# A change to a kernel

A Trainium2 kernel in raw Bass. Each change is traced through the code before it is run; then its result is given, and at the end why.

## The inputs

From the reference program:

~~~python
D_MODEL = 1024
BATCH = 1
SEQ = 512
DEPTH = 1
HEAD_DIM = 64
NSA_HEADS = 8
NSA_KV_GROUPS = 2
SWA_HEADS = 8
SWA_KV_GROUPS = 2
FOX_HEADS = 8
MIX_WIDTH = 8 * HEAD_DIM
N_BRANCH = 3
Q_BLOCK = 128
CMP_LEN = 32
CMP_STRIDE = 16
CMP_HIDDEN = 256
SLC_LEN = 64
SLC_TOPK = 8
NSA_WINDOW = 256
SWA_WINDOW = 128
N_BUCKETS = 32
MAX_DISTANCE = 128
D_FF = 256 * ((8 * D_MODEL // 3 + 255) // 256)
CONV_WIDTH = 3
RMS_EPS = 1e-6
NEG_INF = -1e30
FORCE_SCORE = 1e9
N_QK_GAINS = 6
KV_A = NSA_KV_GROUPS * HEAD_DIM
KV_B = SWA_KV_GROUPS * HEAD_DIM
IN_SPLITS = (
    ('a_q', NSA_HEADS * HEAD_DIM), ('a_kc', KV_A), ('a_vc', KV_A), ('a_ks', KV_A), ('a_vs', KV_A),
    ('a_kw', KV_A), ('a_vw', KV_A), ('a_gate', NSA_HEADS * 3),
    ('b_q', SWA_HEADS * HEAD_DIM), ('b_k', KV_B), ('b_v', KV_B),
    ('c_q', FOX_HEADS * HEAD_DIM), ('c_k', FOX_HEADS * HEAD_DIM), ('c_v', FOX_HEADS * HEAD_DIM),
    ('c_f', FOX_HEADS),
    ('merge', N_BRANCH * D_MODEL),
)
DEPTH_2 = 2
def setup_inputs(seed=0):
    out = dict(first_inputs(seed))
    for name, value in second_inputs(seed + 1).items():
        if name != "x":
            out[name + "_2"] = value
    return out
def setup_inputs(seed=0):
    import zlib
    import numpy as np
    out = dict(_drawn_inputs(seed))
    spreads = {}
    factors = {'qk_gain': 2.922,
     'sinks': 7.727,
     'conv_b': 3.78,
     'b_ada_2': 2.752,
     'q_scale_2': 8.0,
     'k_scale_2': 8.0,
     'sgu_ln_g_2': 25.069,
     'sgu_ln_b_2': 25.059,
     'b_spatial_2': 25.528,
     'w_branch_a_2': 3.224}
    for name, (base, spread) in spreads.items():
        noise = np.random.default_rng([zlib.crc32(name.encode()), seed]).standard_normal(out[name].shape)
        drawn = base * np.exp(spread * noise) if base else spread * noise
        out[name] = jnp.asarray(drawn.astype(out[name].dtype))
    for name, factor in factors.items():
        out[name] = (out[name] * factor).astype(out[name].dtype)
    return out
~~~

## The kernel

This version passes the check below. Parts that the changes do not touch are left out, as marked.

~~~python
from contextlib import ExitStack
import numpy as np
import concourse.bass as bass
from concourse import mybir
F32 = mybir.dt.float32
R32 = mybir.dt.float32r
ACT = mybir.ActivationFunctionType
ALU = mybir.AluOpType
AX = mybir.AxisListType
P = 128
T = 512
TT = T // P
D = 1024
DK = D // P
HD = 64
# ... lines 16 to 19 left out
FT = F_HID // P
FH = FT // 2
N_CMP = 31
# ... lines 23 to 34 left out
NORM_W = 4 * MAX_NORMED + MAX_NORMED * P
# ... lines 36 to 41 left out
    ident = np.eye(P, dtype=np.float32)
    block = ((p // HD) == (c // HD)).astype(np.float32)
# ... lines 44 to 50 left out
    square = np.concatenate([ident, block, win, causal, seen, foxsel], axis=1).astype(np.float32)
# ... lines 52 to 75 left out
    before = (np.arange(P)[:, None] < np.arange(P)[None, :]).astype(np.float32)
# ... lines 77 to 85 left out
    norm = np.zeros((P, NORM_W), np.float32)
# ... lines 87 to 91 left out
CST_W = 897 + H
# ... lines 93 to 99 left out
class Program:
    def __init__(self, nc, dram):
        self.nc, self.dram, self.previous, self.stages = nc, dram, None, 0
    def sb(self, ctx, name, shape, dtype=F32):
        return ctx.enter_context(self.nc.sbuf_tensor(f"{name}_{self.stages}", shape, dtype))
    def ps(self, ctx, name, shape):
        return ctx.enter_context(self.nc.psum_tensor(f"{name}_{self.stages}", shape, F32))
    def stage(self, *names, pool_dma=()):
        return Stage(self, names, pool_dma)
# ... lines 109 to 114 left out
        self.prog, self.names, self.pool_dma = prog, names + pool_dma, pool_dma
# ... lines 116 to 120 left out
        self.block = nc.Block()
        block = self.block.__enter__()
        before = self.prog.previous
        if before is not None and before.sems:
            @block.sync
            def _(sp):
                for name, sem in zip(before.names, before.sems):
                    if name not in before.pool_dma:
                        sp.sem_clear(sem)
        if before is not None and before.pool_dma:
            @block.gpsimd
            def _(pool):
                for name, sem in zip(before.names, before.sems):
                    if name in before.pool_dma:
                        pool.dma_reset(range(sem.num, sem.num + 1))
                        pool.sem_clear(sem)
# ... lines 137 to 158 left out
    def slot(self, c, k, n, at=0):
# ... lines 160 to 173 left out
    SEMS = ("hi_ready", "lo_ready", "piece_used")
    BUFFERS = 3
    def __init__(self, prog, ctx, ring, pieces):
        self.ring, self.pieces = ring, pieces
# ... lines 178 to 182 left out
    def round(self, act, s, i):
        chunk, view, leaves = self.pieces[i]
        self.ring.wait(act, chunk)
        if i >= self.BUFFERS:
            act.wait_ge(s["piece_used"], i - self.BUFFERS + 1)
        act.copy(self.like(view, self.hi[:, i % self.BUFFERS, :, :]), view).then_inc(s["hi_ready"], 1)
    def rest(self, dve, s, i):
        chunk, view, leaves = self.pieces[i]
        dve.wait_ge(s["hi_ready"], i + 1)
        hi, lo = [self.like(view, x[:, i % self.BUFFERS, :, :]) for x in (self.hi, self.lo)]
        dve.tensor_tensor(lo, view, hi.bitcast(F32), ALU.subtract).then_inc(s["lo_ready"], 1)
        if leaves:
            dve.wait_ge(s["lo_ready"], i + 1)
            dve.sem_inc(self.ring.used, 1)
# ... lines 197 to 207 left out
        self.prog, self.cond, self.first, self.end = prog, cond, first, end
# ... lines 209 to 211 left out
        self.bank = prog.ps(ctx, "ada_sums", [P, 4 * (end - first)])
# ... lines 213 to 254 left out
            def _(pe):
                self.sum_columns(pe, self.all_rows)
# ... lines 257 to 268 left out
            def _(sp):
                for sem in self.loaded + [self.row, self.summed]:
                    sp.sem_clear(sem)
def split_pair(prog, ctx):
    return [prog.sb(ctx, name, [P, DK, T], R32) for name in ("h_hi", "h_lo")]
# ... lines 274 to 276 left out
        def _(act):
            for k in range(src.shape[1]):
                act.copy(hi[:, k, :], src[:, k, :]).then_inc(s["hi_ready"], 1)
        @block.vector
        def _(dve):
            for k in range(src.shape[1]):
                dve.wait_ge(s["hi_ready"], k + 1)
                dve.tensor_tensor(lo[:, k, :], src[:, k, :], hi[:, k, :].bitcast(F32), ALU.subtract)
def rows(w, k=DK):
    return w.rearrange("(k p) n -> p k n", p=P)
def vectors(prog, ring, groups, also=()):
# ... lines 288 to 290 left out
        bank = prog.ps(ctx, "lines_turned", [P, len(groups), P])
# ... lines 292 to 304 left out
            def _(pe):
                pe.wait_ge(s["loaded"], 16 * sum(len(views) for dst, views in groups))
                for i, (dst, views) in enumerate(groups):
                    n = dst.shape[-1]
                    last = pe.transpose(bank[:, i, 0:n], lines[0:n, i, :], prog.ident[0:n, 0:n])
                last.then_inc(s["turned"], 1)
            @block.vector
            def _(dve):
                dve.wait_ge(s["turned"], 1)
                for i, (dst, views) in enumerate(groups):
                    dve.tensor_copy(dst, bank[:, i, 0:dst.shape[-1]])
# ... lines 316 to 321 left out
        sq = prog.sb(ctx, "squares", [P, 2, T])
        root = prog.sb(ctx, "root", [P, T])
        rstd = prog.sb(ctx, "rstd", [P, T])
# ... lines 325 to 336 left out
            def _(pe):
                for k in range(DK):
                    pe.wait_ge(s["squared"], k + 1)
                    pe.matmul(total[:, :], prog.ones[:, :], sq[:, k % 2, :], start=(k == 0),
                              stop=(k == DK - 1)).then_inc(s["summed"], 1)
            @block.vector
            def _(dve):
                dve.wait_ge(s["root_ready"], 1)
                dve.reciprocal(rstd[:, :], root[:, :]).then_inc(s["rstd_ready"], 1)
                dve.wait_ge(s["rstd_ready"], 1)
                for k in range(DK):
                    dve.scalar_tensor_tensor(out=dst[:, k, :], in0=src[:, k, :], scalar=gain[:, k:k + 1],
                                             in1=rstd[:, :], op0=ALU.mult, op1=ALU.mult)
def transpose_tiles(prog, jobs, pieces=1):
# ... lines 351 to 358 left out
            def _(pe):
                for j, (sources, dst) in enumerate(jobs):
                    if j >= 4:
                        pe.wait_ge(s["emptied_dve"] if j % 2 == 0 else s["emptied_act"], (j - 4) // 2 + 1)
                    for i, src in enumerate(sources):
                        last = pe.transpose(banks[:, j % 4, i * P:(i + 1) * P], src, prog.ident[:, :])
                    last.then_inc(s["turned"], 1)
            @block.vector
            def _(dve):
                for j in range(0, len(jobs), 2):
                    dve.wait_ge(s["turned"], j + 1)
                    dve.tensor_copy(jobs[j][1], bank(j)).then_inc(s["emptied_dve"], 1)
            @block.scalar
            def _(act):
                for j in range(1, len(jobs), 2):
                    act.wait_ge(s["turned"], j + 1)
                    act.copy(jobs[j][1], bank(j)).then_inc(s["emptied_act"], 1)
# ... lines 376 to 380 left out
        last = 0
        for n, (j, x, gain) in enumerate(normed):
# ... lines 383 to 391 left out
def project_heads(prog, ring, tiles, h, end, normed, turned, tables=(), forget=None, sinks=None):
    nc, d = prog.nc, prog.dram
    h_hi, h_lo = h
    n_rows = 2 * MAX_NORMED
    with ExitStack() as ctx:
        sq = prog.sb(ctx, "squares", [P, 2, T])
        root = prog.sb(ctx, "root", [n_rows, T])
        rstd = prog.sb(ctx, "rstd", [n_rows, T])
# ... lines 400 to 403 left out
        spread = prog.ps(ctx, "spread", [P, 2, T])
        pieces = []
# ... lines 406 to 408 left out
        split = Split(prog, ctx, ring, pieces)
# ... lines 410 to 431 left out
                def _(pool):
                    forget.clear_rows(pool, s)
# ... lines 434 to 437 left out
                def sum_squares(n):
                    pe.wait_ge(s["squared"], n + 1)
                    first = n_rows - 2 - 2 * n
                    pe.matmul(total[:, :], gather[:, first:first + n_rows], sq[:, n % 2, :], start=(n == 0),
                              stop=(n == len(normed) - 1)).then_inc(s["summed"], 1)
# ... lines 443 to 481 left out
                def square(n):
                    j, x, gain = normed[n]
                    act.wait_ge(s["emptied_dve"] if j % 2 == 0 else s["emptied_act"], j // 2 + 1)
                    if n >= 2:
                        act.wait_ge(s["summed"], n - 1)
                    act.activation(sq[:, n % 2, :], x, ACT.Square).then_inc(s["squared"], 1)
# ... lines 488 to 547 left out
        self.prog, self.tables, self.group, self.order = prog, tables, group, order
# ... lines 549 to 593 left out
class Forget:
    SEMS = ("bias_loaded", "logs_ready", "rows_clear", "rows_step")
    def __init__(self, prog, ctx, f, left, right):
        self.prog, self.f, self.left, self.right = prog, f, left, right
# ... lines 598 to 620 left out
    def rows(self, dve, s, step):
        work, left, right, minus, prog = self.work, self.left, self.right, self.minus, self.prog
        if step == 0:
            dve.wait_ge(s["logs_ready"], 4)
            dve.wait_ge(s["rows_clear"], 2)
            dve.scalar_tensor_tensor(out=work[:, 2, :], in0=work[:, 0, :], scalar=0.0, in1=work[:, 1, :], op0=ALU.min,
                                     op1=ALU.subtract).then_inc(s["rows_step"], 1)
# ... lines 628 to 634 left out
        elif step in (3, 4):
            base = HD * (step - 3)
            lo, hi = slice(base, base + H), slice(base + 32, base + 32 + H)
            dve.wait_ge(s["rows_step"], step)
# ... lines 639 to 649 left out
def attention(prog, units, oT):
    nc = prog.nc
    with ExitStack() as ctx:
# ... lines 653 to 661 left out
        with prog.stage("scores_ready", "logits_ready", "probs_ready", "scaled", "turned_ready", "probsT_ready",
# ... lines 663 to 710 left out
            def _(act):
                def exponentials(u):
# ... lines 713 to 718 left out
                    act.activation(prob[:, u % 6, 0:x["n"]], prob[:, u % 6, 0:x["n"]], ACT.Exp,
                                   bias=low[:, u % 8:u % 8 + 1], scale=-1.0,
# ... lines 721 to 735 left out
            def _(dve):
                link = Chain(s["dve_step"], dve)
                def logits(u):
# ... lines 739 to 743 left out
                    bias = prog.zeros[:, 0:x["n"]] if x["bias"] is None else x["bias"]
# ... lines 745 to 747 left out
                def scale(u):
# ... lines 749 to 759 left out
                    else:
                        dve.tensor_scalar(probs, probs, a, x["factor"], ALU.mult, ALU.mult).then_inc(s["scaled"], 1)
                def empty(p):
                    m = units[2 * p]["tile"][0]
                    dve.wait_ge(s["summed_ready"], 2 * p + 2)
                    dve.tensor_copy(oT[:, m, :], summed[:, m % 2, :]).then_inc(s["out_ready"], 1)
# ... lines 766 to 774 left out
def unit(q, k, n, v, tile, opens, closes, bias=None, extra=None, sink=None, minus_sink=None, factor=None, first=True,
         last=True):
    return dict(q=q, k=k, n=n, v=v, tile=tile, opens=opens, closes=closes, bias=bias, extra=extra, sink=sink,
                minus_sink=minus_sink, factor=factor, first=first, last=last)
def half(h):
    return slice(HD * (h % 2), HD * (h % 2) + HD)
def first_chunks(d):
# ... lines 782 to 789 left out
        at, listed = 0, []
# ... lines 791 to 812 left out
    for part in range(2):
# ... lines 814 to 816 left out
        for m in range(DK // 2):
            add(f"w_down_{part}", wd[:, part * FH:(part + 1) * FH, m * 256:(m + 1) * 256])
    return chunks, out
def first_block(prog, xT, mod, late):
    nc, d = prog.nc, prog.dram
    chunks, at = first_chunks(d)
    with ExitStack() as ctx:
        ada_small = prog.sb(ctx, "ada_small", [P, 6 * DK * LAYERS + DK])
        pos = late[:, 0:32].rearrange("p (w l) -> p w l", w=2)
        cond = ada_small[:, 6 * DK * LAYERS:6 * DK * LAYERS + DK]
        ring = Ring(prog, ctx, chunks, 3, 32 * P)
        small = prog.sb(ctx, "small", [P, 6 + 2 * DK + 4 * FT])
        at_norm, at_taps = 6, 6 + 2 * DK
        gains = small[:, 0:6]
# ... lines 831 to 836 stand in the diff
            heads = mixers.enter_context(ExitStack())
            prog.gather = prog.sb(heads, "gather", [P, NORM_W])
            prog.zeros = prog.sb(heads, "zeros", [P, T])
            x_tok = oT[:, 0:2, :, :].rearrange("p a b n -> p (a b n)").rearrange("p (t n) -> p t n", t=TT)
            with prog.stage("loaded") as (block, s):
                @block.sync
                def _(sp):
                    for t in range(TT):
                        sp.dma_start(x_tok[:, t, :], d["x"][0, t * P:(t + 1) * P, :]).then_inc(s["loaded"], 16)
                    sp.dma_start(prog.gather[:, :], d["cst_norm"]).then_inc(s["loaded"], 16)
                    sp.wait_ge(s["loaded"], 16 * TT + 16)
                @block.gpsimd
                def _(pool):
                    pool.memset(prog.zeros[:, :], 0.0)
# ... lines 851 to 867 left out
                def _(dve):
                    for g in (0, 2, 4):
                        dve.tensor_scalar(gains[:, g:g + 1], gains[:, g:g + 1], HD ** -0.5, None, ALU.mult)
                    for l in range(LAYERS):
                        q_scale = late[:, 32 + l * SMALL + 4 * DK:32 + l * SMALL + 4 * DK + 1]
                        dve.tensor_scalar(q_scale, q_scale, HD ** -0.5, None, ALU.mult)
                @block.scalar
                def _(act):
                    act.activation(cond, cond, ACT.Silu)
            transpose_tiles(prog, [([x_tok[:, t, m * P:(m + 1) * P] for t in range(TT)], xT[:, m, :])
                                   for m in range(DK)])
            with ExitStack() as whole:
                hT = prog.sb(whole, "hT", [P, DK, T])
                norm_model(prog, xT, norm_mix, hT)
                split_tiles(prog, hT, *h)
            with ExitStack() as biased:
                tables_b = prog.sb(biased, "tables_b", [P, H, 256])
                mixer_a(prog, ring, at, h, oT, gains, pos, tables_b)
                mixer_b(prog, ring, at, h, oT, gains, tables_b)
            mixer_c(prog, ring, at, h, oT, gains)
            heads.close()
            with ExitStack() as merged:
# ... lines 890 to 906 stand in the diff
            def _(sp):
                ring.clear(sp)
WHOLE = slice(0, T)
def feature_tiles(ring, chunk, stride, start, dst):
    w = ring.slot(chunk, DK, stride)
    return [(chunk, w[:, :, start + i * P:start + (i + 1) * P], [(ALL, WHOLE, dst[:, i, :])])
            for i in range(dst.shape[1])]
def twin_tiles(ring, chunk, stride, start, dst, shifted=False):
    w = ring.slot(chunk, DK, stride)
    parts = []
    for g in range(2):
        parts.append((half(g), WHOLE, dst[LEFT, g, :]))
# ... lines 919 to 923 left out
def mixer_a(prog, ring, at, h, oT, gains, pos, tables_b):
    nc, d = prog.nc, prog.dram
    with ExitStack() as ctx:
# ... lines 927 to 953 left out
        for m in range(H // 2):
            for t in range(TT):
                tile = (m, slice(t * P, (t + 1) * P))
                for branch in range(3):
                    for h in (2 * m, 2 * m + 1):
# ... lines 959 to 963 left out
                        if branch == 0:
                            n = (t + 1) * P
                            units.append(unit(query, kT[side, 0, g, 0:n], n,
                                              [(P, v_tok[:, j, g * HD:(g + 1) * HD]) for j in range(t + 1)], tile,
                                              bias=tables[:, h, T - n:T], factor=gate, **ends))
                        elif branch == 1:
                            j0 = max(0, t - 2)
                            n = (t + 1 - j0) * P
                            units.append(unit(query, kT[side, 1, g, j0 * P:j0 * P + n], n,
                                              [(P, w_tok[:, j, g * HD:(g + 1) * HD]) for j in range(j0, t + 1)], tile,
                                              bias=near[:, h, :] if t >= 2 else tables[:, h, T - n:T], factor=gate,
                                              **ends))
                        else:
                            n = 7 + 8 * t
                            first = 415 - P * t
                            units.append(unit(query, kcT[side, g, 0:n], n, [(n, vc[0:n, g, :])], tile,
                                              bias=tables[:, h, first:first + 16 * (n - 1) + 1:16],
                                              factor=factors[:, h:h + 1] if t == 0 else gate, **ends))
        attention(prog, units, oT[:, 0, :, :])
def compress(prog, ring, at, cT, kcT, vc, pos, gain, tables, near, w_tok, factors):
    nc, d = prog.nc, prog.dram
    with ExitStack() as ctx:
# ... lines 986 to 992 left out
        sq = prog.sb(ctx, "squares", [P, 2 * N_CMP])
        root = prog.sb(ctx, "root", [n_rows, 2 * N_CMP])
        rstd = prog.sb(ctx, "rstd", [n_rows, 2 * N_CMP])
        total = prog.ps(ctx, "total", [P, T])
        with prog.stage("loaded", "window_ready", "hidden_ready", "gelu_ready", "keys_made", "out_ready", "keys_ready",
                        "squared", "summed", "root_ready", "rstd_ready", "spread_ready") as (block, s):
            @block.sync
            def _(sp):
                for which in range(2):
                    sp.dma_start(w2[:, which, :, :], rows(d["cmp_w2"][0, which], 2)).then_inc(s["loaded"], 16)
                ring.run_ahead(sp, at["cmp_w1"] + 2)
            @block.tensor
            def _(pe):
# ... lines 1006 to 1026 left out
                pe.wait_ge(s["squared"], 1)
# ... lines 1028 to 1038 left out
                pe.matmul(total[:, 0:2 * N_CMP], prog.gather[0:n_rows, 2 * n_rows:2 * n_rows + P], rstd[:, :], start=True,
                          stop=True).then_inc(s["spread_ready"], 1)
            @block.vector
            def _(dve):
# ... lines 1043 to 1058 left out
                dve.wait_ge(s["root_ready"], 1)
                dve.reciprocal(rstd[:, :], root[:, :]).then_inc(s["rstd_ready"], 1)
                dve.wait_ge(s["spread_ready"], 1)
# ... lines 1062 to 1066 left out
            def _(act):
# ... lines 1068 to 1074 left out
                act.activation(sq[:, :], keys, ACT.Square).then_inc(s["squared"], 1)
                act.wait_ge(s["summed"], 1)
                act.activation(root[:, :], total[0:n_rows, 0:2 * N_CMP], ACT.Sqrt, bias=prog.eps[0:n_rows, 0:1],
                               scale=1.0 / HD).then_inc(s["root_ready"], 1)
# ... lines 1079 to 1138 left out
def merge_branches(prog, ring, c0, h, oT, y, n_branch, ada=None):
    nc = prog.nc
    n = n_branch * DK
    h_hi, h_lo = h
    y_hi, y_lo = y
    with ExitStack() as ctx:
# ... lines 1145 to 1147 left out
        whole = [oT[:, m // 4, m % 4, :] for m in range(DK)]
        last_unit = (n_branch - 1) * DK
        gate = prog.sb(ctx, "gate", [P, T])
        gate_ps = prog.ps(ctx, "gate_ps", [P, 2, T])
        branch_ps = prog.ps(ctx, "branch_ps", [P, 2, T])
        pieces = []
# ... lines 1154 to 1157 left out
        split = Split(prog, ctx, ring, pieces)
        with prog.stage(*Split.SEMS, "o_rounded", "o_split", "gate_ready", "part_ready", "added",
                        "y_rounded") as (block, s):
            @block.sync
            def _(sp):
                ring.run_ahead(sp, c0 + n)
# ... lines 1164 to 1180 left out
            def _(act):
                def round_branch(b, k):
                    act.copy(o_hi[b][:, k, :], oT[:, b, k, :]).then_inc(s["o_rounded"], 1)
                def sigmoid(i):
                    act.wait_ge(s["piece_used"], 3 * i + 2)
                    if i >= 1:
                        act.wait_ge(s["part_ready"], i)
                    act.activation(gate[:, :], gate_ps[:, i % 2, :], ACT.Sigmoid).then_inc(s["gate_ready"], 1)
                def round_y(m):
                    act.wait_ge(s["part_ready"], last_unit + m + 1)
                    act.copy(y_hi[:, m, :], whole[m]).then_inc(s["y_rounded"], 1)
# ... lines 1192 to 1213 left out
            def _(dve):
                def rest_of_branch(b, k):
                    dve.wait_ge(s["o_rounded"], 4 * b + k + 1)
                    dve.tensor_tensor(o_lo[b][:, k, :], oT[:, b, k, :], o_hi[b][:, k, :].bitcast(F32),
                                      ALU.subtract).then_inc(s["o_split"], 1)
                def weigh(i):
# ... lines 1220 to 1222 left out
                    dve.wait_ge(s["piece_used"], 3 * i + 3)
# ... lines 1224 to 1226 left out
                    dve.tensor_tensor(gate[:, :], branch_ps[:, i % 2, :], gate[:, :], ALU.mult).then_inc(s["added"], 1)
                    dve.wait_ge(s["added"], i - DK + 1)
# ... lines 1229 to 1233 left out
                for i in range(n):
# ... lines 1235 to 1245 left out
                        weigh(i - 1)
                    split.rest(dve, s, 3 * i + 2)
                    if i >= last_unit + 2:
                        rest_of_y(i - last_unit - 2)
                    if ada:
                        ada.add_rows(dve, ADA_A)
# ... lines 1252 to 1258 stand in the diff
        pieces = []
        for m in range(DK):
# ... lines 1261 to 1272 stand in the diff
                    for half in range(2):
# ... lines 1274 to 1285 stand in the diff
                    dve.wait_ge(s["piece_used"], 2 * m + 2)
                    scale = 1.0 if factor is None else factor[:, m:m + 1]
                    dve.scalar_tensor_tensor(out=xT[:, m, :], in0=banks[:, m % 4, :], scalar=scale, in1=xT[:, m, :],
                                             op0=ALU.mult, op1=ALU.add).then_inc(s["added"], 1)
                for m in range(DK):
                    split.rest(dve, s, 2 * m)
                    split.rest(dve, s, 2 * m + 1)
                    if m >= 1:
                        add(m - 1)
# ... lines 1295 to 1301 stand in the diff
    ada_up = part * ADA_D * (FH + DK)
    ada_down = ada_up + ADA_D * FH
    with ExitStack() as ctx:
        hid_hi, hid_lo = [prog.sb(ctx, name, [P, FH, T], R32) for name in ("hid_hi", "hid_lo")]
        with ExitStack() as up:
            taps = prog.sb(up, "taps", [P, 2, T])
            whole = prog.sb(up, "hid_whole", [P, 2, T])
# ... lines 1309 to 1341 stand in the diff
                                       scale=conv_w[:, 2, f0 + m:f0 + m + 1]).then_inc(s["tap_ready"], 1)
                    def gelu(m):
                        act.wait_ge(s["conv_ready"], m + 1)
                        act.activation(taps[:, m % 2, :], taps[:, m % 2, :], ACT.Gelu_apprx_tanh,
                                       bias=conv_b[:, f0 + m:f0 + m + 1]).then_inc(s["gelu_ready"], 1)
# ... lines 1347 to 1357 stand in the diff
                        split.round(act, s, 4 * m + 3)
                        if m >= 1:
                            round_hid(m - 1)
                        tap(m)
                        if m + 1 < FH:
                            split.round(act, s, 4 * m + 4)
                    gelu(FH - 1)
                    round_hid(FH - 1)
                @block.vector
                def _(dve):
                    def conv(m):
                        dve.wait_ge(s["tap_ready"], m + 1)
                        for i in (1, 2):
                            dve.scalar_tensor_tensor(out=taps[:, m % 2, i:T], in0=gate_ps[:, m % 2, 0:T - i],
                                                     scalar=conv_w[:, 2 - i, f0 + m:f0 + m + 1], in1=taps[:, m % 2, i:T],
                                                     op0=ALU.mult, op1=ALU.add).then_inc(s["conv_ready"] if i == 2 else s["step"], 1)
                            if i == 1:
                                dve.wait_ge(s["step"], m + 1)
                    def product(m):
                        dve.wait_ge(s["gelu_ready"], m + 1)
                        dve.wait_ge(s["piece_used"], 4 * m + 4)
                        if m >= 2:
                            dve.wait_ge(s["rest_ready"], m - 1)
                        dve.tensor_tensor(whole[:, m % 2, :], up_ps[:, m % 2, :], taps[:, m % 2, :],
                                          ALU.mult).then_inc(s["hid_ready"], 1)
                    def rest_of_hid(m):
# ... lines 1384 to 1392 stand in the diff
                        split.rest(dve, s, 4 * m + 3)
                        if m >= 1:
                            rest_of_hid(m - 1)
                        conv(m)
                        ada.add_rows(dve, ADA_D)
                        if m + 1 < FH:
                            split.rest(dve, s, 4 * m + 4)
                    product(FH - 1)
                    rest_of_hid(FH - 1)
        with ExitStack() as down:
            banks = prog.ps(down, "down", [P, 4, T])
            c1 = at[f"w_down_{part}"]
            starts = (0, 4, 8)
            pieces = []
# ... lines 1407 to 1411 left out
            with prog.stage(*Split.SEMS, "added") as (block, s):
                @block.sync
                def _(sp):
                    ring.run_ahead(sp, c1 + DK // 2)
                @block.tensor
                def _(pe):
                    for m in range(DK):
                        if m >= 4:
                            pe.wait_ge(s["added"], m - 3)
                        for j, k in enumerate(starts):
                            split.product(pe, s, n * m + j, banks[:, m % 4, :], hid_hi, hid_lo, k, j == 0, j == n - 1)
                        ada.sum_columns(pe, ada_down + ADA_D * (m - 1))
                @block.scalar
                def _(act):
                    for i in range(n * DK):
                        if i % n == 0:
                            ada.load(act, ada_down + ADA_D * (i // n - 1))
                        split.round(act, s, i)
                @block.vector
                def _(dve):
                    def add(m):
                        dve.wait_ge(s["piece_used"], n * (m + 1))
                        dve.tensor_tensor(xT[:, m, :], banks[:, m % 4, :], xT[:, m, :], ALU.add).then_inc(s["added"], 1)
# ... lines 1435 to 1445 left out
EXPERTS, TOP, GROUPS, TOP_GROUPS = 64, 8, 8, 4
# ... lines 1447 to 1459 left out
        at, listed = 0, []
# ... lines 1461 to 1479 left out
class Experts:
    WHOLE, FIRST, SECOND = range(3)
# ... lines 1482 to 1489 left out
    def up(self, slot):
# ... lines 1491 to 1509 left out
class Passes:
    def __init__(self, prog, ctx):
# ... lines 1512 to 1518 left out
        self.gathered = [ctx.enter_context(nc.semaphore(f"gathered_{b}")) for b in range(2)]
    def parts(self, b):
        return (ALL,) if b == 0 else self.halves
    def select(self, prog, dve, b, es, firsts, seat, info):
# ... lines 1523 to 1525 left out
        for t in range(TT):
            for i, e in enumerate(es):
                part = self.parts(b)[i]
# ... lines 1529 to 1542 left out
        for i, part in enumerate(self.parts(b)):
# ... lines 1544 to 1546 left out
        for i, part in enumerate(self.parts(b)):
# ... lines 1548 to 1554 left out
    def clear(self, pool):
        for sem in self.gathered:
            pool.dma_reset(range(sem.num, sem.num + 1))
            pool.sem_clear(sem)
def token_inputs(prog, ring, at, l, xT, mod, h, qk, tables, qT, kT, v_tok, zT, uT, v):
    nc, d = prog.nc, prog.dram
    h_hi, h_lo = h
    n_rows = 2 * MAX_NORMED
    with ExitStack() as ctx:
        whole = prog.sb(ctx, "h_whole", [P, 2, T])
        vT = prog.sb(ctx, "vT_s", [P, T])
        sq = prog.sb(ctx, "squares", [P, 2, T])
        root = prog.sb(ctx, "root", [n_rows, T])
        rstd = prog.sb(ctx, "rstd", [n_rows, T])
# ... lines 1569 to 1575 left out
        spread = prog.ps(ctx, "spread_rstd", [P, T])
# ... lines 1577 to 1582 left out
        pieces = []
# ... lines 1584 to 1586 left out
        split = Split(prog, ctx, ring, pieces)
# ... lines 1588 to 1611 left out
            def _(pool):
                pool.memset(prog.zeros[:, :], 0.0)
            @block.tensor
            def _(pe):
                def sum_squares(n):
                    pe.wait_ge(s["squared"], n + 1)
                    first = n_rows - 2 - 2 * n
                    pe.matmul(total[0:n_rows, :], prog.gather[:, first:first + n_rows], sq[:, n % 2, :], start=(n == 0),
                              stop=(n == 4)).then_inc(s["summed"], 1)
# ... lines 1621 to 1675 left out
                def round_h(k):
                    act.wait_ge(s["h_made"], k + 1)
                    act.copy(h_hi[:, k, :], whole[:, k % 2, :]).then_inc(s["h_rounded"], 1)
# ... lines 1679 to 1684 left out
                def square(n):
                    act.wait_ge(s["emptied_dve"], by_dve[normed_at[n]])
                    if n >= 2:
                        act.wait_ge(s["summed"], n - 1)
                    act.activation(sq[:, n % 2, :], heads[n], ACT.Square).then_inc(s["squared"], 1)
# ... lines 1690 to 1724 left out
                def make_h(k):
                    if k >= 2:
                        dve.wait_ge(s["h_split"], k - 1)
                    dve.tensor_scalar(whole[:, k % 2, :], xT[:, k, :], mod[:, SCALE1 + k:SCALE1 + k + 1],
                                      mod[:, SHIFT1 + k:SHIFT1 + k + 1], ALU.mult, ALU.add).then_inc(s["h_made"], 1)
                def rest_of_h(k):
                    dve.wait_ge(s["h_rounded"], k + 1)
                    dve.tensor_tensor(h_lo[:, k, :], whole[:, k % 2, :], h_hi[:, k, :].bitcast(F32),
                                      ALU.subtract).then_inc(s["h_split"], 1)
# ... lines 1734 to 1825 left out
            def _(sp):
                sp.dma_start(w_s[:, :, :], d["w_spatial_2"][l].rearrange("g i j -> i g j")).then_inc(s["loaded"], 16)
                sp.dma_start(b_s[:, :], d["b_spatial_2"][l]).then_inc(s["loaded"], 16)
                sp.dma_start(pairs[:, :], d["cst_pairs"]).then_inc(s["loaded"], 16)
# ... lines 1830 to 1851 left out
            def _(act):
                for j in range(2):
                    act.wait_ge(s["turned"], j + 1)
                    act.copy(w_sT[:, 4 * j:4 * j + 4, :].rearrange("p g i -> p (g i)"), turned[:, j, :]).then_inc(s["w_ready"], 1)
# ... lines 1856 to 1870 left out
    gain, shift = late_norms[:, 0, :], late_norms[:, 1, :]
    with ExitStack() as ctx:
        hT = prog.sb(ctx, "hT_e", [P, DK, T])
# ... lines 1874 to 1880 left out
        rstd = prog.sb(ctx, "rstd", [P, TT, 2])
# ... lines 1882 to 1902 left out
        before, index = prog.before, prog.index
# ... lines 1904 to 2204 left out
        note, x, gathered, halves = passes.note, passes.x, passes.gathered, passes.halves
        share = prog.sb(ctx, "share", [P, P])
        write_at = ctx.enter_context(nc.sbuf_tensor(f"write_at_{prog.stages}", [P, 2], mybir.dt.uint32))
        xT = prog.sb(ctx, "x_turned", [P, 2, DK, P])
# ... lines 2209 to 2214 left out
        up_ps = prog.ps(ctx, "up_ps", [P, 2, T])
# ... lines 2216 to 2380 left out
                def copy(r, b):
                    j = 2 * r + b
                    act.wait_ge(s["turned"], j + 1)
                    if past(r, 1):
                        all_waited(act, up_made[b], r)
                    act.copy(xT[:, b, 4:8, :].rearrange("p k n -> p (k n)"), turn_ps[:, 1, :]).then_inc(s["copied_act"], 1)
# ... lines 2387 to 2444 left out
                def copy(r, b):
                    j = 2 * r + b
                    dve.wait_ge(s["turned"], j + 1)
                    if past(r, 1):
                        all_waited(dve, up_made[b], r)
                    dve.tensor_copy(xT[:, b, 0:4, :].rearrange("p k n -> p (k n)"),
                                    turn_ps[:, 0, :]).then_inc(s["copied_dve"], 1)
# ... lines 2452 to 2513 left out
        rstd = prog.sb(ctx, "rstd", [P, TT, 2])
# ... lines 2515 to 2626 left out
                def _(pool):
                    pool.wait_ge(s["norm_loaded"], 32)
                    for t in range(TT - 1):
                        finish_rows(pool, t, "scaled", "finished", t + 1)
# ... lines 2631 to 2684 left out
        prog.before, prog.count, prog.index, prog.limits, prog.steps, prog.behind, prog.absent, prog.turns = [
            lists[:, sum(LISTS[0:i]):sum(LISTS[0:i + 1])] for i in range(len(LISTS))]
# ... lines 2687 to 2717 left out
                    def _(sp):
                        ring.clear(sp)
# ... lines 2720 to 2735 left out
                    def _(sp):
                        experts.clear(sp)
                    @block.gpsimd
                    def _(pool):
                        passes.clear(pool)
# ... lines 2741 to 2746 left out
                    def _(sp):
                        sp.sem_clear(shared_loaded)
def build(nc, dram, out):
    prog = Program(nc, dram)
# ... lines 2751 to 2754 left out
        square = prog.sb(ctx, "square", [P, CST_W])
        prog.ones = prog.sb(ctx, "ones", [P, P])
        prog.eps = prog.sb(ctx, "eps", [P, 1])
        prog.ln_eps = prog.sb(ctx, "ln_eps", [P, 1])
        prog.ident = square[:, IDENT:IDENT + P]
        prog.block_ones = square[:, BLOCK:BLOCK + P]
        prog.window = square[:, WIN:WIN + P]
        prog.causal = square[:, CAUSAL:CAUSAL + T]
        prog.seen = square[:, SEEN:SEEN + 1]
        prog.fox = square[:, FOXSEL:FOXSEL + H]
        xT = prog.sb(ctx, "xT", [P, DK, T])
        with prog.stage("loaded") as (block, s):
            @block.sync
            def _(sp):
                sp.dma_start(square[:, :], dram["cst_square"]).then_inc(s["loaded"], 16)
                sp.wait_ge(s["loaded"], 16)
            @block.gpsimd
            def _(pool):
                pool.memset(prog.ones[:, :], 1.0)
                pool.memset(prog.eps[:, :], RMS_EPS)
                pool.memset(prog.ln_eps[:, :], LN_EPS)
# ... lines 2776 to 2798 left out
~~~

## The check

Each version is built for the chip and then run in the instruction-level simulator with its race detector on. The run must end, and the outputs must be finite and agree with the reference within bounds. A version can fail by a data race, a semaphore race, a deadlock, NaN or inf, wrong values, a read of memory that it has not written, or a refusal by the build. The simulator fills memory that was never written with NaN and refuses most reads of bytes that still belong to an earlier tile.

## Change 1, to the kernel above

~~~diff
--- before.py
+++ after.py
@@ -831,6 +831,7 @@
         norm_mix, norm_ffn = small[:, at_norm:at_norm + DK], small[:, at_norm + DK:at_taps]
         conv_w = small[:, at_taps:at_taps + 3 * FT].rearrange("p (i f) -> p i f", i=3)
         conv_b = small[:, at_taps + 3 * FT:at_taps + 4 * FT]
+        ffn_rstd = prog.sb(ctx, "ffn_rstd", [P, 3, TT])
         with ExitStack() as mixers:
             oT = prog.sb(mixers, "oT", [P, 3, 4, T])
             h = split_pair(prog, mixers)
@@ -890,17 +891,13 @@
                 ada = Modulation(prog, merged, cond, 0, ADA_MERGE, 2)
                 y = [prog.sb(merged, name, [P, DK, T], R32) for name in ("y_hi", "y_lo")]
                 merge_branches(prog, ring, at["merge"], h, oT, y, 3, ada)
-                residual_product(prog, ring, at["w_out"], y, xT, ada=ada)
+                residual_product(prog, ring, at["w_out"], y, xT, ada=ada, norm=(oT[:, 2, 0:3, :], ffn_rstd))
                 ada.finish(prog, mod, ada_small)
         with ExitStack() as ffn:
             h = split_pair(prog, ffn)
-            with ExitStack() as whole:
-                hT = prog.sb(whole, "hT_ffn", [P, DK, T])
-                norm_model(prog, xT, norm_ffn, hT)
-                split_tiles(prog, hT, *h)
             ada = Modulation(prog, ffn, cond, ADA_MERGE, ADA * LAYERS, 3)
             for part in range(2):
-                conv_ffn(prog, ring, at, part, h, xT, conv_w, conv_b, ada)
+                conv_ffn(prog, ring, at, part, h, xT, conv_w, conv_b, ada, ffn_rstd[:, 2, :], norm_ffn)
             ada.finish(prog, mod, ada_small)
         with prog.stage("none") as (block, s):
             @block.sync
@@ -1252,7 +1249,7 @@
                 weigh(n - 1)
                 rest_of_y(DK - 2)
                 rest_of_y(DK - 1)
-def residual_product(prog, ring, c0, y, xT, factor=None, ada=None):
+def residual_product(prog, ring, c0, y, xT, factor=None, ada=None, norm=None):
     nc = prog.nc
     with ExitStack() as ctx:
         banks = prog.ps(ctx, "banks", [P, 4, T])
@@ -1261,12 +1258,30 @@
             w = ring.slot(c0 + m // 4, DK, 512)[:, :, (m % 4) * P:(m % 4 + 1) * P]
             pieces += [(c0 + m // 4, w[:, 0:4, :], False), (c0 + m // 4, w[:, 4:8, :], m % 4 == 3)]
         split = Split(prog, ctx, ring, pieces)
-        with prog.stage(*Split.SEMS, "added") as (block, s):
+        if norm:
+            totals = prog.ps(ctx, "totals", [P, 2, T])
+        with prog.stage(*Split.SEMS, "added", "squared", "gathered", "totals_ready", "mass_ready", "root_ready") as (block, s):
             @block.sync
             def _(sp):
                 ring.run_ahead(sp, c0 + 2)
+            if norm:
+                @block.gpsimd
+                def _(pool):
+                    squares, rstd = norm
+                    pool.wait_ge(s["squared"], 1)
+                    for m in range(1, DK - 1):
+                        pool.wait_ge(s["squared"], m + 1)
+                        if m >= 2:
+                            pool.wait_ge(s["gathered"], m - 1)
+                        pool.tensor_tensor(squares[:, 2, :], squares[:, 2, :], squares[:, m % 2, :],
+                                           ALU.add).then_inc(s["gathered"], 1)
             @block.tensor
             def _(pe):
+                def sum_squares(i, source):
+                    for t in range(TT):
+                        last = pe.matmul(totals[:, i, t:t + 1], source[:, t * P:(t + 1) * P], prog.ones[:, 0:1], start=True,
+                                         stop=True)
+                    last.then_inc(s["totals_ready"], 1)
                 for m in range(DK):
                     if m >= 4:
                         pe.wait_ge(s["added"], m - 3)
@@ -1274,12 +1289,31 @@
                         split.product(pe, s, 2 * m + half, banks[:, m % 4, :], *y, 4 * half, half == 0, half == 1)
                     if ada:
                         ada.sum_columns(pe, ADA_B + ADA_C * (m - 1))
+                if norm:
+                    pe.wait_ge(s["gathered"], DK - 2)
+                    sum_squares(0, norm[0][:, 2, :])
+                    pe.wait_ge(s["squared"], DK)
+                    sum_squares(1, norm[0][:, 1, :])
             @block.scalar
             def _(act):
+                def square(m):
+                    squares, rstd = norm
+                    act.wait_ge(s["added"], m + 1)
+                    if m >= 3:
+                        act.wait_ge(s["gathered"], m - 2)
+                    act.activation(squares[:, m % 2 if m else 2, :], xT[:, m, :], ACT.Square).then_inc(s["squared"], 1)
                 for i in range(2 * DK):
                     if ada and i % 2 == 0:
                         ada.load(act, ADA_B + ADA_C * (i // 2 - 1))
                     split.round(act, s, i)
+                    if norm and i % 2 == 1 and i >= 5:
+                        square((i - 5) // 2)
+                if norm:
+                    square(DK - 2)
+                    square(DK - 1)
+                    act.wait_ge(s["mass_ready"], 2)
+                    act.activation(norm[1][:, 1, :], norm[1][:, 0, :], ACT.Sqrt, bias=prog.eps[:, 0:1],
+                                   scale=1.0 / D).then_inc(s["root_ready"], 1)
             @block.vector
             def _(dve):
                 def add(m):
@@ -1295,7 +1329,16 @@
                     if ada:
                         ada.add_rows(dve, ADA_C)
                 add(DK - 1)
-def conv_ffn(prog, ring, at, part, h, xT, conv_w, conv_b, ada):
+                if norm:
+                    rstd = norm[1]
+                    dve.wait_ge(s["totals_ready"], 1)
+                    dve.tensor_copy(rstd[:, 0, :], totals[:, 0, 0:TT]).then_inc(s["mass_ready"], 1)
+                    dve.wait_ge(s["mass_ready"], 1)
+                    dve.wait_ge(s["totals_ready"], 2)
+                    dve.tensor_tensor(rstd[:, 0, :], rstd[:, 0, :], totals[:, 1, 0:TT], ALU.add).then_inc(s["mass_ready"], 1)
+                    dve.wait_ge(s["root_ready"], 1)
+                    dve.reciprocal(rstd[:, 2, :], rstd[:, 1, :])
+def conv_ffn(prog, ring, at, part, h, xT, conv_w, conv_b, ada, rstd, gain):
     nc = prog.nc
     h_hi, h_lo = h
     f0 = part * FH
@@ -1309,33 +1352,49 @@
             gate_ps = prog.ps(up, "gate_ps", [P, 2, T])
             up_ps = prog.ps(up, "up_ps", [P, 2, T])
             c0 = at[f"ffn_{part}"]
+            opens = part == 0
+            if opens:
+                h_whole = prog.sb(up, "h_whole", [P, 2, T])
+                diagonal = prog.sb(up, "diagonal", [P, TT, P])
+                spread = prog.ps(up, "spread_rstd", [P, T])
+            def parts_of(m):
+                order = [(j, half) for j in range(2) for half in range(2)]
+                return [(0, 0), (1, 0), (0, 1), (1, 1)] if opens and m == 0 else order
             pieces = []
             for m in range(FH):
                 width = min(2, FH - m // 2 * 2) * P
-                for j in range(2):
+                for j, half in parts_of(m):
                     w = ring.slot(c0 + m // 2, DK, width, j * DK * width)[:, :, (m % 2) * P:(m % 2 + 1) * P]
-                    pieces += [(c0 + m // 2, w[:, 0:4, :], False),
-                               (c0 + m // 2, w[:, 4:8, :], (m % 2 == 1 or m == FH - 1) and j == 1)]
+                    pieces.append((c0 + m // 2, w[:, 4 * half:4 * half + 4, :],
+                                   (m % 2 == 1 or m == FH - 1) and j == 1 and half == 1))
             split = Split(prog, up, ring, pieces)
             with prog.stage(*Split.SEMS, "tap_ready", "conv_ready", "gelu_ready", "hid_ready", "hid_rounded",
-                            "rest_ready", "step") as (block, s):
+                            "rest_ready", "step", "diagonal_ready", "spread_ready", "h_made", "h_rounded",
+                            "h_split") as (block, s):
                 @block.sync
                 def _(sp):
                     ring.run_ahead(sp, c0 + (FH + 1) // 2)
                 @block.tensor
                 def _(pe):
+                    if opens:
+                        for t in range(TT):
+                            pe.wait_ge(s["diagonal_ready"], t + 1)
+                            last = pe.matmul(spread[:, t * P:(t + 1) * P], prog.ones[:, :], diagonal[:, t, :], start=True,
+                                             stop=True)
+                        last.then_inc(s["spread_ready"], 1)
                     for m in range(FH):
-                        for j, bank in enumerate((gate_ps, up_ps)):
-                            if m >= 2:
+                        for i, (j, half) in enumerate(parts_of(m)):
+                            if m >= 2 and half == 0:
                                 pe.wait_ge(s["conv_ready"] if j == 0 else s["hid_ready"], m - 1)
-                            for half in range(2):
-                                split.product(pe, s, 4 * m + 2 * j + half, bank[:, m % 2, :], h_hi, h_lo, 4 * half,
-                                              half == 0, half == 1)
+                            if opens and m == 0:
+                                pe.wait_ge(s["h_split"], 4 * half + 4)
+                            split.product(pe, s, 4 * m + i, (gate_ps, up_ps)[j][:, m % 2, :], h_hi, h_lo, 4 * half,
+                                          half == 0, half == 1)
                         ada.sum_columns(pe, ada_up + ADA_D * (m - 1))
                 @block.scalar
                 def _(act):
                     def tap(m):
-                        act.wait_ge(s["piece_used"], 4 * m + 2)
+                        act.wait_ge(s["piece_used"], 4 * m + (3 if opens and m == 0 else 2))
                         if m >= 2:
                             act.wait_ge(s["hid_ready"], m - 1)
                         act.activation(taps[:, m % 2, :], gate_ps[:, m % 2, :], ACT.Copy,
@@ -1347,11 +1406,20 @@
                     def round_hid(m):
                         act.wait_ge(s["hid_ready"], m + 1)
                         act.copy(hid_hi[:, m, :], whole[:, m % 2, :]).then_inc(s["hid_rounded"], 1)
+                    def round_h(k):
+                        act.wait_ge(s["h_made"], k + 1)
+                        act.copy(h_hi[:, k, :], h_whole[:, k % 2, :]).then_inc(s["h_rounded"], 1)
                     ada.load(act, ada_up)
                     split.round(act, s, 0)
+                    if opens:
+                        for k in range(DK):
+                            round_h(k)
+                            if k == 3:
+                                split.round(act, s, 1)
                     for m in range(FH):
                         ada.load(act, ada_up + ADA_D * (m - 1))
-                        split.round(act, s, 4 * m + 1)
+                        if m or not opens:
+                            split.round(act, s, 4 * m + 1)
                         if m >= 1:
                             gelu(m - 1)
                         split.round(act, s, 4 * m + 2)
@@ -1384,9 +1452,32 @@
                         dve.wait_ge(s["hid_rounded"], m + 1)
                         dve.tensor_tensor(hid_lo[:, m, :], whole[:, m % 2, :], hid_hi[:, m, :].bitcast(F32),
                                           ALU.subtract).then_inc(s["rest_ready"], 1)
+                    def make_h(k):
+                        if k >= 2:
+                            dve.wait_ge(s["h_split"], k - 1)
+                        dve.scalar_tensor_tensor(out=h_whole[:, k % 2, :], in0=xT[:, k, :], scalar=gain[:, k:k + 1],
+                                                 in1=spread[:, :], op0=ALU.mult, op1=ALU.mult).then_inc(s["h_made"], 1)
+                    def rest_of_h(k):
+                        dve.wait_ge(s["h_rounded"], k + 1)
+                        dve.tensor_tensor(h_lo[:, k, :], h_whole[:, k % 2, :], h_hi[:, k, :].bitcast(F32),
+                                          ALU.subtract).then_inc(s["h_split"], 1)
+                    if opens:
+                        for t in range(TT):
+                            dve.tensor_scalar(diagonal[:, t, :], prog.ident[:, :], rstd[:, t:t + 1], None,
+                                              ALU.mult).then_inc(s["diagonal_ready"], 1)
                     split.rest(dve, s, 0)
+                    if opens:
+                        dve.wait_ge(s["spread_ready"], 1)
+                        make_h(0)
+                        for k in range(1, DK):
+                            make_h(k)
+                            rest_of_h(k - 1)
+                            if k == 4:
+                                split.rest(dve, s, 1)
+                        rest_of_h(DK - 1)
                     for m in range(FH):
-                        split.rest(dve, s, 4 * m + 1)
+                        if m or not opens:
+                            split.rest(dve, s, 4 * m + 1)
                         if m >= 1:
                             product(m - 1)
                         split.rest(dve, s, 4 * m + 2)
~~~

### Trace

1. Hunks in order.
   - `first_block` gains `ffn_rstd` [P,3,TT], 48 bytes per partition.
   - The `w_out` call passes `norm=(oT[:, 2, 0:3, :], ffn_rstd)`. The FFN's `hT_ffn`, `norm_model` and `split_tiles` go, and `conv_ffn` receives `ffn_rstd[:, 2, :]` and `norm_ffn`.
   - `residual_product` gains two PSUM banks `totals`, six semaphore names less the existing `added`, a GpSimd accumulator, ScalarE squares, eight N=1 matmuls and a DVE/ScalarE tail.
   - `conv_ffn` gains `h_whole`, `diagonal`, the bank `spread`, a piece order for m=0 of part 0, five semaphores, and the making of h on DVE and ScalarE.

2. Who else uses `oT[:, 2, 0:3, :]`? Its last readers are `round_branch` and `rest_of_branch` in `merge_branches`, whose stage has ended. `residual_product` multiplies `*y`, which has its own buffers. The squares are therefore alone in that memory, inside `mixers`, which is still open.

3. Square slots. `squares[:, m % 2 if m else 2, :]` gives slots 2,1,0,1,0,1,0,1 for m=0..7. GpSimd adds m=1..6 into slot 2. Its m=1 waits `squared` 1 and 2; m=2 waits `squared` 3 and `gathered` 1; m=6 waits `squared` 7 and `gathered` 5. Each in-place sum waits for the preceding one, so the Trainium skill's warning on the GPSIMD page about consecutive Pool instructions is met. Reuse: square(3) overwrites slot 1 and waits `gathered` 1, the add of m=1. Square(4) waits 2, the add of m=2. Square(7) waits 5, the add of m=5. Square(2) is the first use of slot 0. No overwrite is loose.

4. Is every square counted once? Slot 2 ends with m=0..6 after `gathered` 6, and PE waits `DK - 2` = 6. Slot 1 ends with m=7, and PE waits `squared` 8. The sum covers all eight feature tiles, each after `added` m+1, so it is the norm of the updated xT.

5. Can ScalarE stall the pipeline? At i=5 it waits `added` 1. DVE issues add(0) after rest(2) and rest(3), whose rounds are already issued, and PE needs only pieces 0 and 1. At i=15, square(5) waits `added` 6: add(5) comes after rest(13), and round(13) is issued. Its `gathered` 3 needs only squares 0 to 3. The ada load at i=2m+4 precedes square(m) for m up to 5, and add(m) follows only the `add_rows` of iterations 0 to m. The bodies of `load` and `add_rows` are left out, but for these squares ScalarE has by then issued loads two iterations further on than iteration m's own. No cycle shows in the printed lines.

6. Totals. `source[:, t*P:(t+1)*P]` is a [128 features,128 tokens] stationary operand and `ones[:, 0:1]` the moving one, giving [128 tokens,1] at column t. Each is a closed group, so clearing bits in the bank harms no partial sum. Index 0 and index 1 are different 2 KiB banks, so the DVE copy after `totals_ready` 1 does not meet PE's second set. The first increment sits on the last of four matmuls, and the skill's TensorE page states that matmuls complete in program order.

7. Tail: copy to rstd[0], `mass_ready` 1, waited; add with one PSUM input, `mass_ready` 2; ScalarE waits 2, takes the square root with scale 1/1024 and eps, `root_ready` 1; DVE reciprocal into row 2. Later readers sit in a later stage, beyond the `ada.finish` call. Every step has its wait.

8. PSUM: four `banks`, two `totals` and `ada_sums`, one bank for its few columns here, make seven of eight. In `conv_ffn`: two, two, one `spread`, and `ada_sums`, also within eight unless it spans several banks. `totals` is freed before.

9. SBUF in the up stage grows by 4096 + 2048 bytes. Known large items are ring 49152, h 32768, hid 45056 (FH = 11), xT 16384, split about 12288, taps and whole 8192, `square` and `ones` 4132, then the new 6144: about 174 KB. Modulation's three buffers and some small tensors are left out, so the total cannot be formed; the limit is about 208 KiB. No refusal follows from printed lines.

10. Spread. DVE writes diagonal[t] = ident × rstd[:, t], and PE waits `diagonal_ready` t+1. ones.T @ diagonal puts rstd of token n in every partition. The last matmul raises `spread_ready`; DVE waits for it before make_h(0). The four matmuls share a bank in disjoint columns with no accumulation, and DVE does not read it earlier. make_h has xT in SBUF, a [P,1] gain and one PSUM input: legal.

11. h pipeline. make_h(0), make_h(1), rest_of_h(0), then make_h(2) waits `h_split` 1, after ScalarE's round_h(0) and DVE's own read. make_h(4) waits 3, issued at k=3. make_h(7) waits 6. rest_of_h(k) waits `h_rounded` k+1, which itself follows `h_made` k+1. Both slots are closed.

12. Deadlock over the moved piece 1? ScalarE: round(0), round_h 0..3, round(1), round_h 4..7. DVE: at k=4 make_h(4), rest_of_h(3), rest(1), which waits `hi_ready` 2. round(1) needs round_h(3), fed by `h_made` 4, already issued. PE product 0 needs `h_split` 4, then product 2 needs 8; DVE reaches 8 without needing `piece_used`. round(3) waits `piece_used` 1 after all round_h calls. The counts advance.

13. Piece order at m=0: (0,0),(1,0),(0,1),(1,1), with the same `parts_of` building the pieces and driving PE. Gate's sum closes at piece 2, and `tap(0)` waits 3; product(0) waits 4. Gate and up groups are open together but in separate banks, so `start` on one leaves the other's bits alone. For m≥1, i = 2j+half matches the old numbering, including the leave flag at j=1, half=1. In the loops, piece 1 is skipped only when `opens` and m=0, so each is rounded once.

14. PE waits at m≥2 with `half == 0`: the gate wait falls at i=0 and the up wait at i=2, as formerly. Part 1 has `opens` false and reuses h_hi and h_lo, which nobody rewrites. xT is changed by part 0's down product only after h was built.

15. Weighing: no fault is found. The riskiest new access is ScalarE overwriting a square slot that GpSimd may still read; `act.wait_ge(s["gathered"], m - 2)` closes it. What remains is the SBUF total with left-out items. The forecast is a pass.

Verdict before the run: it passes the check (chance of passing: 88 in 100).

### Result

The version passed the check. It also gave the right result on a Trainium2 chip.

## Why change 1 passed

A near version failed with a data race:

~~~text
PsumBankConflict: PSUM bank conflict (core 0): PE WRITE(totals_15) and the earlier DVE READ(totals_15) both use PSUM bank 5, partitions 0-31, and nothing orders them: the earlier instruction is DVE instruction #1140 and engine PE is only synchronized with DVE instructions through #1139.
Prior Instruction I-8408 : DVE TensorCopy wait:S[totals_ready_16]>=1 out=[dt.float32@ffn_rstd_1_set:[[12, 128], [1, 4]]] in=[dt.float32@totals_15_set:[[8, 128], [1, 4]]]  update:S[mass_ready_16]++1
[cut]
~~~

From that version to this one:

~~~diff
--- before.py
+++ after.py
@@ -1260,5 +1260,5 @@
         split = Split(prog, ctx, ring, pieces)
         if norm:
-            totals = prog.ps(ctx, "totals", [P, 2, TT])
+            totals = prog.ps(ctx, "totals", [P, 2, T])
         with prog.stage(*Split.SEMS, "added", "squared", "gathered", "totals_ready", "mass_ready", "root_ready") as (block, s):
             @block.sync
@@ -1333,8 +1333,8 @@
                     rstd = norm[1]
                     dve.wait_ge(s["totals_ready"], 1)
-                    dve.tensor_copy(rstd[:, 0, :], totals[:, 0, :]).then_inc(s["mass_ready"], 1)
+                    dve.tensor_copy(rstd[:, 0, :], totals[:, 0, 0:TT]).then_inc(s["mass_ready"], 1)
                     dve.wait_ge(s["mass_ready"], 1)
                     dve.wait_ge(s["totals_ready"], 2)
-                    dve.tensor_tensor(rstd[:, 0, :], rstd[:, 0, :], totals[:, 1, :], ALU.add).then_inc(s["mass_ready"], 1)
+                    dve.tensor_tensor(rstd[:, 0, :], rstd[:, 0, :], totals[:, 1, 0:TT], ALU.add).then_inc(s["mass_ready"], 1)
                     dve.wait_ge(s["root_ready"], 1)
                     dve.reciprocal(rstd[:, 2, :], rstd[:, 1, :])
@@ -1415,7 +1415,10 @@
                         for k in range(DK):
                             round_h(k)
+                            if k == 3:
+                                split.round(act, s, 1)
                     for m in range(FH):
                         ada.load(act, ada_up + ADA_D * (m - 1))
-                        split.round(act, s, 4 * m + 1)
+                        if m or not opens:
+                            split.round(act, s, 4 * m + 1)
                         if m >= 1:
                             gelu(m - 1)
@@ -1470,7 +1473,10 @@
                             make_h(k)
                             rest_of_h(k - 1)
+                            if k == 4:
+                                split.rest(dve, s, 1)
                         rest_of_h(DK - 1)
                     for m in range(FH):
-                        split.rest(dve, s, 4 * m + 1)
+                        if m or not opens:
+                            split.rest(dve, s, 4 * m + 1)
                         if m >= 1:
                             product(m - 1)
~~~

The weak place is the pair of partial norms. PE closes set 0 with `last.then_inc(s["totals_ready"], 1)`. It then writes set 1 after waiting only for `pe.wait_ge(s["squared"], DK)`, while DVE copies set 0 out after `totals_ready` 1. No PE wait names `mass_ready`, so the copy and the second four matmuls may overlap.

`totals = prog.ps(ctx, "totals", [P, 2, T])` makes this sound. One index is 512 fp32, or 2048 bytes, so index 0 and index 1 lie in different banks. DVE's later read of index 1 waits for `totals_ready` 2.

The near version used `[P, 2, TT]`: 8 fp32, 32 bytes, both sets in one bank. Its message names that pair, the DVE copy I-8408 reading `totals_15` and a PE write of `totals_15`, both in bank 5, with PE synchronized with DVE only through #1139. Disjoint columns do not help. The deciding rule, in the message and in the Trainium skill's PSUM page, is that two engines are kept apart by bank and 32-partition quadrant, not by address.

The moved piece 1 is also sound: `round` and `rest` each handle it once, and neither waits for a product that needs a later `h_split`.

The trace in hindsight. The forecast was right. Step 6 decided it: it placed index 0 and index 1 in different 2 KiB banks and named the DVE copy against PE's second set. Step 15 ranked the reused square slot as the riskiest access, though the near version failed at the bank pair that step 6 had closed. Step 9 rested on left-out buffers, step 8 on the unprinted width of `ada_sums`, and step 5 on the left-out bodies of `load` and `add_rows`. The pass settles that space sufficed in SBUF and PSUM and that the order of loads does not deadlock.

To carry over. When a change lets PE write a second small PSUM result while DVE reads the first, compute the byte offset of each index and check that they fall in different 2 KiB banks, or that a wait orders the two; disjoint columns of one bank are not enough.
